# A change to a kernel

A Trainium2 kernel in raw Bass. Each change is traced through the code before it is run; then its result is given, and at the end why.

## The inputs

From the reference program:

~~~python
D_MODEL = 1024
BATCH = 1
SEQ = 512
DEPTH = 1
MIX_WIDTH = D_MODEL
A_HEADS = 4
A_DV = MIX_WIDTH // 2 // A_HEADS
A_DK = A_DV // 2
B_HEADS = 4
B_DV = MIX_WIDTH // 2 // B_HEADS
B_DK = B_DV // 2
A_QK = A_HEADS * A_DK
A_V = A_HEADS * A_DV
B_QK = B_HEADS * B_DK
B_V = B_HEADS * B_DV
GLA_RANK = 16
GLA_GATE_TEMP = 16.0
CONV_W = 3
D_FF = 2816
CHUNK = 64
EPS = 1e-6
IN_WIDTHS = (2 * A_QK, A_V, A_V, 4 * A_HEADS, B_QK, B_QK, B_V, B_V, 2 * GLA_RANK)
IN_COLS = 2 * A_QK + A_V + A_V + 4 * A_HEADS + B_QK + B_QK + B_V + B_V + 2 * GLA_RANK
DEPTH_2 = 2
N_EVEN = (DEPTH_2 + 1) // 2
N_ODD = DEPTH_2 // 2
MEM_LEN = 256
XA_HEADS = 4
XA_HEAD_DIM = D_MODEL // XA_HEADS
POOL_W = D_MODEL // 2
POOL_WINDOWS = (2, 4, 8, 16)
N_POOL_GROUPS = len(POOL_WINDOWS)
POOL_GROUP = POOL_W // N_POOL_GROUPS
CONV_W_2 = D_MODEL // 2
CONV_K = 31
MLA_HEADS = 16
QK_NOPE = 64
QK_ROPE = 32
V_HEAD = 64
Q_LORA = 384
KV_LORA = 256
ROPE_THETA = 10000.0
Q_BLOCK = 128
FFN_CONV_K = 3
NEG = -1e30
def setup_inputs(seed=0):
    out = dict(first_inputs(seed))
    for name, value in second_inputs(seed + 1).items():
        if name != "x":
            out[name + "_2"] = value
    return out
def setup_inputs(seed=0):
    import zlib
    import numpy as np
    out = dict(_drawn_inputs(seed))
    spreads = {}
    factors = {'mlstm_conv_b': 3.42,
     'gla_b': 8.0,
     'ffn_conv_b': 4.706,
     'norm_mix_g_2': 8.0,
     'norm_xa_g_2': 8.0,
     'norm_mem_g_2': 8.0,
     'norm_ffn_g_2': 8.0,
     'ffn_conv_b_2': 8.0,
     'pool_scale_2': 8.0,
     'conv_dw_b_2': 22.59,
     'conv_ln_g_2': 21.65,
     'conv_ln_b_2': 30.372,
     'mla_q_norm_g_2': 8.0,
     'mla_kv_norm_g_2': 8.0,
     'final_norm_g_2': 8.419}
    for name, (base, spread) in spreads.items():
        noise = np.random.default_rng([zlib.crc32(name.encode()), seed]).standard_normal(out[name].shape)
        drawn = base * np.exp(spread * noise) if base else spread * noise
        out[name] = __import__('jax').numpy.asarray(drawn.astype(out[name].dtype))
    for name, factor in factors.items():
        out[name] = (out[name] * factor).astype(out[name].dtype)
    return out
~~~

## The kernel

This version passes the check below. Parts that the changes do not touch are left out, as marked.

~~~python
import numpy as np
import concourse.bass as bass
from concourse import mybir
from contextlib import ExitStack
F32 = mybir.dt.float32
F32R = mybir.dt.float32r
I32 = mybir.dt.int32
ALU = mybir.AluOpType
ACT = mybir.ActivationFunctionType
AX = mybir.AxisListType
P = 128
S = 512
D = 1024
KD = D // P
NB = S // P
MEM = 256
# ... lines 17 to 19 left out
RING = 4
# ... lines 21 to 74 left out
SEQ = []
# ... lines 76 to 78 left out
    elif _n in ("a_v", "b_qk"):
# ... lines 80 to 91 left out
    elif _n in ("w_dq", "k_nope", "q_pe", "q_nope"):
# ... lines 93 to 95 left out
POS = {_key: _i for _i, _key in enumerate(SEQ)}
MEMORY = [POS[_n, _i] for _n in ("a_o", "b_r") for _i in range(4)]
GATES = len(MEMORY)
# ... lines 99 to 166 left out
TILE0, _at = {}, 0
for _n, _ in TILES:
    if _n not in TILE0:
        TILE0[_n] = _at
        _at += sum(len(_c) for _m, _c in TILES if _m == _n)
BANK, TURN, TILE_DONE = [0] * _at, [0] * _at, [None] * _at
# ... lines 173 to 182 left out
    elif _n in ("b_v", "q_pe") and _i < 3 or _n == "mla_v" and 4 <= _i < 7:
        _others += 1
        TILE_DONE[_t] = ("tile", _others)
    elif _n in ("a_v", "b_v", "q_pe"):
        TILE_DONE[_t] = ("unit", POS[_n, _count[_n] - 1] + 1)
    elif _n in ("mem_k0a", "mem_k0b"):
# ... lines 189 to 191 left out
    elif _n in _count:
# ... lines 193 to 197 left out
NORMS = ["mix_pre", "ffn_pre", "mem0", "mix2_0", "mem1", "xa0", "ffn2_0", "mix2_1", "xa1", "ffn2_1"]
# ... lines 199 to 208 left out
POSTS = {"post0": ("w_out", (("norm_b", 2), ("w_out", 6))), "post1": ("ff0_d2", (("ff0_d2", 2), ("ff0_d2", 5)))}
def key_tile(i):
    return TILE0["mem_k0a"] + i // 2 if i < 4 else TILE0["mem_k0b"] + i - 4
def program(nc, x_t, mem_t, positions, weights, pool_w, gla_w2, vecs, consts, masks, out):
    ctx = ExitStack()
    with ctx:
# ... lines 215 to 221 left out
        def sem(name):
            return ctx.enter_context(nc.semaphore(name))
        XT = at("XT", [P, KD, S])
        hn_at = place[0]
        hnH = at("hnH", [P, KD, S], F32R)
        hnL = at("hnL", [P, KD, S], F32R)
        act_at = place[0]
        actH = at("actH", [P, KD, S], F32R)
        actL = at("actL", [P, KD, S], F32R)
        mix_at = place[0]
        MIX = at("MIX", [P, KD, S])
# ... lines 233 to 244 left out
        ssq = at("ssq", [P, S])
        sq = at("sq", [P, 2, S])
# ... lines 247 to 257 left out
        Y = at("Y", [P, NB, 4, P], offset=o); o += 8256
# ... lines 259 to 263 left out
        decayed = (run0, run1)
        gateO = at("gateO", [P, 4, S], offset=o)
# ... lines 266 to 281 left out
        gateR = at("gateR", [P, 4, S], offset=mix_at)
        PM0 = at("PM0", [P, NB, S], offset=mix_at)
        PM = [PM0, PM1]
        fade1 = at("fade1", [P, 2, 2, S], offset=mix_at + 4 * KB2)
# ... lines 286 to 296 left out
        fades = at("fades", [P, 2, S], offset=o); o += 2 * KB2
# ... lines 298 to 356 left out
        def v(name, i=0):
            return VT[:, VEC[name] + i:VEC[name] + i + 1]
        def c(name, w=P):
            return CT[:, CONST[name]:CONST[name] + w]
        ident, ones, past, future = c("ident"), c("ones"), c("past"), c("future")
        upto, since, twice, neg_future = c("upto"), c("since"), c("twice"), c("neg_future")
        bank = [ctx.enter_context(nc.psum_tensor(f"bank{i}", [P, S], F32)) for i in range(8)]
# ... lines 364 to 367 left out
        tile_done = sem("tile_done")
# ... lines 369 to 374 left out
        hi_ready, hn_ready = sem("hi_ready"), sem("hn_ready")
        rstd_ready = sem("rstd_ready")
        v_step, a_step = sem("v_step"), sem("a_step")
        out_done = sem("out_done")
        named = {}
        def sig(name):
            if name not in named:
                named[name] = sem(name)
            return named[name]
        def tile_wait(eng, n):
            kind, count = TILE_DONE[n]
            eng.wait_ge(unit_done if kind == "unit" else tile_done, count)
        def gone_wait(eng, n):
            eng.wait_ge(evacuated[BANK[n]], TURN[n] + 1)
        def free(ins, n):
            ins.then_inc(evacuated[BANK[n]], 1)
        def psum(n):
            return bank[BANK[n]]
        def walk(t, rows, first, dims):
            a = t[rows, 0, 0:1]
            return bass.AP(a.tensor, a.offset + first, [list(a.ap[0])] + [d for d in dims if d[1] > 1])
# ... lines 396 to 408 left out
        NORM = {n: i for i, n in enumerate(NORMS)}
        WIDTH = {n: w for n, _, w in UNITS}
        COUNT = {n: k for n, k, _ in UNITS}
        LAST = {n: max(POS[n, i] for i in range(k)) + 1 for n, k, _ in UNITS}
        block = ctx.enter_context(nc.Block())
        runs = []
# ... lines 415 to 421 stand in the diff
        @block.sync
        def _(sp):
            def load(u, slot, w):
                sp.dma_start(raw[:, slot, 0:w], weights[u, :, 0:w]).then_inc(loaded[slot], 16)
            def exchange():
                for i in range(4):
                    gone_wait(sp, TILE0["a_qk"] + i)
                for pair in range(2):
                    for half in range(2):
                        sp.dma_start(qkO[64 - 64 * half:P - 64 * half, pair, :, :],
                                     qkA[64 * half:64 * half + 64, pair::2, :]).then_inc(sig("exchanged"), 16)
            for u0, n, w, kind, ahead in runs:
# ... lines 434 to 436 left out
                while i0 < n and (u0 + i0 < RING or (n - i0) % RING):
                    if u0 + i0 >= RING:
                        sp.wait_ge(split, u0 + i0 - RING + 1)
# ... lines 440 to 457 left out
        def _(pool):
# ... lines 459 to 462 left out
            def split_lead():
                pool.wait_ge(loaded[0], 16)
                src = raw[:, 0, 0:8 * 48].rearrange("p (k c) -> p k c", k=KD)
                hi, lo = (t[:, 0, 0:8 * 48].rearrange("p (k c) -> p k c", k=KD) for t in (wH, wL))
                parts = ((slice(0, 32), slice(16, 48)), (slice(32, 48), slice(0, 16)))
                for to, at_ in parts:
                    ins = nc.gpsimd.tensor_tensor(hi[:, :, to], src[:, :, at_],
                                                  nothing.unsqueeze(1).broadcast_to([P, KD, at_.stop - at_.start]), ALU.add)
                ins.then_inc(hi_split, 1)
                pool.wait_ge(hi_split, 1)
                for to, at_ in parts:
                    ins = nc.gpsimd.tensor_tensor(lo[:, :, to], src[:, :, at_], hi[:, :, to].bitcast(F32), ALU.subtract)
                ins.then_inc(split, 1)
            def split_unit(u, slot, turn, w):
# ... lines 477 to 480 left out
                nc.gpsimd.tensor_tensor(wL[:, slot, 0:w], raw[:, slot, 0:w], wH[:, slot, 0:w].bitcast(F32),
                                        ALU.subtract).then_inc(split, 1)
            def probabilities(h):
                for t, b, _, o in SCORE_AT:
                    probs = EM[:, h % 2, b, 0:(b + 1) * P]
                    if o != 2:
# ... lines 487 to 497 stand in the diff
                            slot = (u0 + j) % RING
                            pool.wait_ge(sig("memory_hi"), i * RING + (taken[0] + j + 1))
                            nc.gpsimd.tensor_tensor(wL[:, slot, 0:w], raw[:, slot, 0:w],
                                                    wH[:, slot, 0:w].bitcast(F32), ALU.subtract).then_inc(split, 1)
# ... lines 502 to 504 left out
                while i0 < n and (u0 + i0 < RING or (n - i0) % RING):
                    u = u0 + i0
# ... lines 507 to 520 left out
        def _(pe):
            mm = nc.tensor.matmul
            def claim(n):
                if TURN[n] > 0:
                    pe.wait_ge(evacuated[BANK[n]], TURN[n])
            def three(out_, aH, aL, bH, bL, first, last):
                mm(out_, aH, bH, start=first, stop=False)
                mm(out_, aH, bL, start=False, stop=False)
# ... lines 529 to 535 stand in the diff
                    if k == 0:
                        pe.wait_ge(split, u + 1)
                        claim(n)
                    cut = slice(k * P, k * P + P)
                    last = three(psum(n)[:, 0:cols], wH[:, u % RING, cut], wL[:, u % RING, cut],
                                 bH[:, k, :], bL[:, k, :], k == 0, k == kd - 1)
                    if k == kd - 1:
# ... lines 543 to 550 stand in the diff
                            part(i, k)
                    if at_ in after:
                        after[at_]()
            def project_natural(name, aH, aL, kd, blocks, tile0, u0, units, after={}):
                for i in range(units):
                    u = u0 + i
                    pe.wait_ge(split, u + 1)
                    ks = [k for k in (2 * i, 2 * i + 1) if k < kd]
# ... lines 559 to 570 left out
            def row_sums(n, norm, cols=S):
                pe.wait_ge(sq_used, SQ_END[norm])
                claim(n)
                mm(psum(n)[:, 0:cols], ones, ssq[:, 0:cols], start=True, stop=True).then_inc(tile_done, 1)
            def col_sums(n, norm, blocks=NB):
# ... lines 576 to 579 left out
                last.then_inc(tile_done, 1)
# ... lines 581 to 593 left out
            def feed_forward(f, norm):
                for t, chunks in enumerate(THIRDS):
                    if t == 0:
                        project(f"ff{f}_gu0", hnH, hnL, ready=lambda k: wait_hn(norm, k), lead=3 if f == 0 else 2,
                                after={3 if f == 0 else 1: lambda: row_sums(TILE0[f"row_sum_f{f}"], norm)})
                    else:
                        project(f"ff{f}_gu{t}", hnH, hnL)
                    project(f"ff{f}_d{t}", actH, actL, kd=chunks, lead=2,
                            after={3: lambda: row_sums(TILE0["mem_sums"], "mem", MEM)} if (f, t) == (0, 0) else {},
                            ready=lambda k: gone_wait(pe, TILE0[f"ff{f}_gu{t}"] + 2 * k + 1))
# ... lines 604 to 635 left out
            def cumulate():
# ... lines 637 to 640 left out
                for heads, tri in ((slice(0, 4), upto), (slice(4, 8), since)):
                    mm(sums[:, :, heads], tri, logf[:, :, heads], start=True, stop=False)
                    for apart in range(1, NB):
                        later, earlier = slice(apart, NB), slice(0, NB - apart)
                        to, src = (later, earlier) if heads.start == 0 else (earlier, later)
# ... lines 646 to 762 left out
            def turn_head(h):
# ... lines 764 to 768 left out
                last.then_inc(tile_done, 1)
            def head_sum(h):
# ... lines 771 to 773 left out
                mm(psum(n)[:, :], ones, sq[:, h % 2, :], start=True, stop=True).then_inc(tile_done, 1)
            for cc in range(2):
                for lev in range(10):
# ... lines 777 to 780 left out
                    elif lev > 1:
                        pe.wait_ge(sig("level_qk"), cc * 8 + lev - 1)
# ... lines 783 to 785 left out
                    for half in range(2 if lev == 9 else 1):
                        for hh in range(2):
                            claim(tile0 + (2 * hh + half if lev == 9 else hh))
                        for j in ((2 * half, 2 * half + 1) if lev == 9 else range(NB)):
                            for hh in range(2):
                                rows = slice(64 * hh, 64 * hh + 64)
                                n = tile0 + (2 * hh + half if lev == 9 else hh)
                                own = slice(j * P, j * P + P)
# ... lines 794 to 808 left out
                                if j == (2 * half + 1 if lev == 9 else NB - 1):
                                    last.then_inc(tile_done, 1)
                    if cc == 1 and lev in (1, 3, 5, 7):
                        turn_head(lev // 2)
                for hh in range(2):
# ... lines 814 to 824 left out
                    for j in range(NB):
                        to = slice(256, 512) if j < 2 else slice(0, 256)
                        last = mm(psum(n)[:, to], val[j], P2[:, hh, j, :], start=False, stop=(j == NB - 1))
                    last.then_inc(tile_done, 1)
            head_sum(0)
            head_sum(1)
            def mixed_ready(k):
                if k == 2:
                    head_sum(2)
                    head_sum(3)
                gone_wait(pe, TILE0["y_turn"] + k if k < 4 else TILE0["norm_b"] + k - 4)
# ... lines 836 to 844 stand in the diff
            post_sums("post1")
            for i in (1, 2, 3):
                memory_key(i)
            def cross_attention(l):
                norm = f"xa{l}"
                project(f"xq{l}", hnH, hnL, ready=lambda k: wait_hn(norm, k), lead=2,
                        after={1: lambda: row_sums(TILE0[f"row_sum_x{l}"], norm)})
                base = TILE0[f"xatt{l}"]
                def scores(h):
                    for pair in range(2):
# ... lines 855 to 862 left out
                        last.then_inc(tile_done, 1)
                def turn(h):
                    for pair in range(2):
# ... lines 866 to 872 left out
                        last.then_inc(tile_done, 1)
                def values(h):
                    gone_wait(pe, xtile(base, "t", h, 1))
                    for f in range(2):
# ... lines 877 to 881 left out
                        last.then_inc(tile_done, 1)
# ... lines 883 to 886 left out
                    if h > 0:
                        values(h - 1)
                turn(3)
# ... lines 890 to 896 stand in the diff
                n = TILE0["pool"] + g
                pe.wait_ge(sig("pooled"), g + 1)
                claim(n)
                mm(psum(n)[:, :], pwt[:, g, :], pooled[:, g, :], start=True, stop=True).then_inc(tile_done, 1)
            def memory_values(l, g, after={}):
                project_natural(f"mem_v{l}", memH[l], memL[l], KD, 2, TILE0[f"mem_v{l}"] + 2 * g,
                                POS[f"mem_v{l}", 4 * g], 4, after=after)
            def conv_mean():
# ... lines 905 to 909 left out
                mm(psum(n)[:, :], ones, ssq[:, :], start=False, stop=True).then_inc(tile_done, 1)
            def conv_variance():
# ... lines 912 to 916 left out
                last.then_inc(tile_done, 1)
# ... lines 918 to 921 left out
            project("mem_k1", memH[1], memL[1], cols=MEM, ready=lambda k: wait_hn("mem1", k), lead=2,
                    after={1: lambda: pool_group(1), 5: lambda: pool_group(2)})
# ... lines 924 to 1124 left out
        def _(act):
            step, nsq = [0], [0]
            run = nc.scalar.activation
            def link(ins):
                step[0] += 1
                ins.then_inc(a_step, 1)
                act.wait_ge(a_step, step[0])
# ... lines 1132 to 1154 left out
            def memory_high(i):
                u = MEMORY[i]
                act.wait_ge(loaded[u % RING], 16 * (u // RING + 1))
                act.wait_ge(unit_done, u - RING + 1)
                run(wH[:, u % RING, :], raw[:, u % RING, :], ACT.Copy).then_inc(sig("memory_hi"), 1)
# ... lines 1160 to 1207 left out
            def conv_middle(i):
                act.wait_ge(sig("qk_in"), i + 1)
                run(psum(TILE0["a_qk"] + i)[:, :], cpad[:, i % 2, 2:2 + S], ACT.Identity, bias=v("mconv_b", i),
                    scale=v("mconv_w", 3 * i + 1)).then_inc(sig("conv_mid"), 1)
# ... lines 1212 to 1231 left out
            free(run(guardC[:, :, :, :], psum(n)[:, 0:64].rearrange("p (d b h) -> p d b h", d=2, b=NB), ACT.Exp,
                     scale=-1.0), n)
            def first_values():
                act.wait_ge(sig("rcol_ready"), 1)
                for b in range(NB):
                    n = TILE0["a_v"] + b
                    tile_wait(act, n)
                    free(run(VA[:, b, :, 0:P], psum(n)[:, :].rearrange("p (h e) -> p h e", h=4), ACT.Copy,
                             scale=rcol[:, b:b + 1]), n)
            def decay(i):
# ... lines 1242 to 1246 left out
                for j in (range(NB - 1, -1, -1) if d == 0 else range(NB)):
                    diag = slice(j * P, j * P + P)
                    rest = slice(j * P + P, S) if d == 0 else slice(0, j * P)
                    own = aN[:, j, h + 4 * d:h + 4 * d + 1]
# ... lines 1251 to 1254 left out
            def first_fade(i):
                act.wait_ge(sig("log_a_made"), i + 1)
                run(fade1[:, 1 - i // 2, i % 2, :], zc[:, :], ACT.Exp, scale=1.0 / 16).then_inc(sig("first_fade"), 1)
# ... lines 1258 to 1267 left out
            for i in range(9):
# ... lines 1269 to 1274 left out
                elif i > 4:
# ... lines 1276 to 1282 left out
                    free(run(VB[:, i - 5, :], psum(n)[:, :], ACT.Copy, scale=rcol[:, i - 5:i - 4]), n)
            def key_copies(cc):
                gone_wait(act, TILE0["b_qk"] + 2 + cc)
                tile_wait(act, TILE0["nd7"] + 1 if cc else TILE0["s3"] + 3)
                run(decayed[cc][:, ::3, :], qkB[:, 1, cc, :].unsqueeze(1).broadcast_to([P, 2, S]), ACT.Copy)\
                    .then_inc(sig("keys_copied"), 1)
            def key_mix(cc, lev):
                h = 2 ** (lev - 1)
                act.wait_ge(sig("keys_wide"), cc * 8 + lev - 1)
# ... lines 1292 to 1298 stand in the diff
            for cc in range(2):
                for lev in range(1, 10):
                    if 2 <= lev <= 7:
# ... lines 1302 to 1307 stand in the diff
                        for h in (2 * lev - 4, 2 * lev - 3):
                            gone_wait(act, TILE0[f"nd{2 * h + 1}"])
                            gone_wait(act, TILE0[f"nd{2 * h + 1}"] + 1)
                            for b in range(NB):
                                run(sq[:, h % 2, b * P:b * P + P], Y[:, b, h, :], ACT.Square, accum_out=ysq[:, 4 * h + b:4 * h + b + 1])\
# ... lines 1313 to 1322 left out
                    if cc == 1 and lev in (3, 5, 7, 9):
                        h = (lev - 3) // 2
                        act.wait_ge(sig("head_out"), h + 1)
                        run(actH[:, h, :], psum(TILE0["y_turn"] + h)[:, :], ACT.Copy).then_inc(sig("y_hi"), 1)
# ... lines 1327 to 1338 left out
                for i in range(4):
                    gone_wait(act, TILE0[("a_o", "b_r")[cc]] + i)
                    gate = (gateO, gateR)[cc]
                    run(gate[:, i, :], gate[:, i, :], (ACT.Sigmoid, ACT.Silu)[cc]).then_inc(sig("gate_act"), 1)
# ... lines 1343 to 1347 left out
            def head_root(h):
# ... lines 1349 to 1351 left out
                run(psum(n)[:, :], psum(n)[:, :], ACT.Exp, scale=-0.5).then_inc(sig("head_root"), 1)
            def head_high(h):
                act.wait_ge(sig("head_out"), 4 + h + 1)
                run(actH[:, 4 + h, :], psum(TILE0["norm_b"] + h)[:, :], ACT.Copy).then_inc(sig("y_hi"), 1)
# ... lines 1356 to 1363 left out
            head_root(2)
            head_high(1)
            head_root(3)
# ... lines 1367 to 1372 stand in the diff
                n, first = TILE0[post], KD * list(POSTS).index(post)
                nc.scalar.preload_act_table_set("natural_log_exp_and_others")
                tile_wait(act, n)
                free(run(psum(n)[:, :], psum(n)[:, :], ACT.Ln, bias=v("eps"), scale=1.0 / D), n)
                gone_wait(act, n)
                run(psum(n)[:, :], psum(n)[:, :], ACT.Exp, scale=-0.5).then_inc(rstd_ready, 1)
                def new_square(c_):
                    act.wait_ge(sig("x_copied_back"), first + c_ + 1)
                    square(XT[:, c_, :], dst=MIX[:, c_, :])
                for c_ in range(KD):
# ... lines 1383 to 1392 stand in the diff
                post_chunk(n, m)
            post_norm("post0", "ffn_pre")
            act.dma_start(memT[:, :, :], mem_t.rearrange("(k p) m -> p k m", p=P)).then_inc(mem_in, 16)
            act.dma_start(posI[:, :], positions).then_inc(mem_in, 16)
# ... lines 1397 to 1407 stand in the diff
                n = TILE0["mem_k1"] + i if l else key_tile(i)
                tile_wait(act, n)
                if l == 0 and i < 4:
                    free(run(KT[0][:, 2 * (i // 2):2 * (i // 2) + 2, :],
                             psum(n)[:, :].rearrange("p (t m) -> p t m", t=2), ACT.Copy), n)
                else:
                    free(run(KT[l][:, i, :], psum(n)[:, 0:MEM], ACT.Copy), n)
            def memory_values(l, half):
# ... lines 1416 to 1419 left out
            def pool_take(g):
                n = TILE0["pool"] + g
                tile_wait(act, n)
                run(actH[:, g, :], psum(n)[:, :], ACT.Copy, scale=v("pool_scale", g)).then_inc(sig("pool_hi"), 1)
            def window_input(g):
                gone_wait(act, TILE0["pc_in"] + g)
# ... lines 1426 to 1429 left out
                run(window_bank(g)[:, :], upad[:, g, PADU:], ACT.Copy).then_inc(sig("window_copied"), 1)
            def window_copy(g, i):
                act.wait_ge(sig("windows"), SUM_COUNT[g, i - 1])
                run(win[g % 2][:, PADU:], window_bank(g)[:, :], ACT.Copy).then_inc(sig("window_copied"), 1)
            for i in (0, 2):
                memory_key(0, i)
            for c_ in range(4):
                act.wait_ge(sig("gate_scaled"), c_ + 1)
                n = TILE0["pc_in"] + 8 + c_
                if c_ >= 2:
                    gone_wait(act, TILE0["pc_in"] + 4 + c_ - 2)
# ... lines 1441 to 1445 left out
            for i in range(28):
# ... lines 1447 to 1454 left out
                if i == 6:
                    act.wait_ge(sig("conv31"), 2 * CONV_K)
                    act.wait_ge(unit_done, LAST["pc_in"])
# ... lines 1458 to 1475 left out
            run(meanb[:, :], psum(n)[:, :], ACT.Copy, scale=1.0 / S).then_inc(sig("mean_copied"), 1)
# ... lines 1477 to 1484 left out
            run(psum(n)[:, :], lnb[:, :], ACT.Exp, scale=-0.5).then_inc(sig("ln_root"), 1)
            run(rstd[:, :], lnb[:, :], ACT.Exp, scale=-0.5).then_inc(rstd_ready, 1)
# ... lines 1487 to 1656 left out
        def _(dve):
            step, nsq, nhn, nroot, nconv, posts = [0], [0], [0], [0], [0], [0]
            tt, ts, stt = nc.vector.tensor_tensor, nc.vector.tensor_scalar, nc.vector.scalar_tensor_tensor
            def link(ins):
                step[0] += 1
                ins.then_inc(v_step, 1)
                dve.wait_ge(v_step, step[0])
            def add_squares(first, cols=S, src=None):
                dve.wait_ge(sq_ready, nsq[0] + 1)
                s_ = sq[:, nsq[0] % 2, 0:cols] if src is None else src
                if first:
                    ins = nc.vector.tensor_copy(ssq[:, 0:cols], s_)
                else:
                    ins = tt(ssq[:, 0:cols], ssq[:, 0:cols], s_, ALU.add)
                ins.then_inc(sq_used, 1)
                nsq[0] += 1
                dve.wait_ge(sq_used, nsq[0])
            def low(dst, src, gain, hi):
                dve.wait_ge(hi_ready, nhn[0] + 1)
                stt(dst, src, gain, hi.bitcast(F32), ALU.mult, ALU.subtract).then_inc(hn_ready, 1)
# ... lines 1677 to 1684 left out
            def scaled(dst, n, rows=slice(0, P)):
                tile_wait(dve, n)
                free(tt(dst, psum(n)[rows, :], rstd[rows, :], ALU.mult), n)
            def convolve(pad, acc, left, right, w, q):
# ... lines 1689 to 1691 left out
                stt(acc, pad[:, right:right + S], v(w, 3 * q + 2), acc, ALU.mult, ALU.add).then_inc(sig("conv_done"), 1)
# ... lines 1693 to 1701 left out
            def feed_forward(f, next_norm):
# ... lines 1703 to 1707 left out
                for t, chunks in enumerate(THIRDS):
# ... lines 1709 to 1722 left out
                    for m in range(KD):
# ... lines 1724 to 1739 left out
                        if t == 2 and m > 0:
                            norm_chunk(next_norm, m - 1)
                if f == 0:
                    post_squares("ff0_d2", KD - 1)
                else:
                    norm_chunk(next_norm, KD - 1)
# ... lines 1746 to 1751 stand in the diff
                else:
                    free(tt(ssq[:, :], psum(n)[:, :], ssq[:, :], ALU.add), n)
                gone_wait(dve, n)
            def post_norm(post, gain, next_norm):
                first = KD * list(POSTS).index(post)
                root = psum(TILE0[post])[:, :]
                root_wait()
                for name, m in POSTS[post][1]:
# ... lines 1760 to 1770 stand in the diff
                    stt(fresh, fresh, v(gain, c_), XT[:, c_, :], ALU.mult, ALU.add).then_inc(sig("x_new"), 1)
                    if c_ > 0:
                        new_low(c_ - 1)
                new_low(KD - 1)
                for c_ in range(KD):
                    add_squares(c_ == 0, src=MIX[:, c_, :])
            for s_ in range(2):
                link(nc.vector.memset(cpad[:, s_, 0:2], 0.0))
# ... lines 1779 to 1784 left out
            for c_ in range(KD):
                dve.wait_ge(sq_ready, nsq[0] + 1)
                if c_ == 0:
                    ins = nc.vector.tensor_copy(bank[5][:, :], sq[:, 0, :])
                else:
                    ins = tt(bank[5][:, :] if c_ < KD - 1 else ssq[:, :], bank[5][:, :], sq[:, c_ % 2, :], ALU.add)
                ins.then_inc(sq_used, 1)
# ... lines 1792 to 1834 left out
            def weights(i):
                h, d = i // 2, i % 2
                gone_wait(dve, TILE0[f"max{i}"])
                for j in range(NB):
                    n = TILE0[f"s{h}"] + j
                    tile_wait(dve, n)
                    cols = slice(j * P, S) if d == 0 else slice(0, j * P + P)
# ... lines 1842 to 1846 left out
            def output_m(i):
# ... lines 1848 to 1851 left out
                for g in range(2):
                    tile_wait(dve, n + g)
                    ins = tt(dnm[:, d, 2 * g:2 * g + 2], sums(g), guardC[:, d, 2 * g:2 * g + 2, h + 4 * d], ALU.max)
                link(ins)
                for g in range(2):
                    own = dnm[:, d, 2 * g:2 * g + 2]
                    ins = stt(own, sums(g), -1.0, own, ALU.mult, ALU.max)
                link(ins)
                link(nc.vector.reciprocal(dni[:, d, :], dnm[:, d, :]))
                for b in range(NB):
                    src = psum(n + b // 2)[:, (b % 2) * (P + 1):(b % 2) * (P + 1) + P]
                    own = dni[:, d, b:b + 1]
                    if d == 0:
                        ins = ts(Y[:, b, h, :], src, own, None, ALU.mult)
                    else:
                        ins = stt(Y[:, b, h, :], src, own, Y[:, b, h, :], ALU.mult, ALU.add)
                    if b % 2:
                        free(ins, n + b // 2)
# ... lines 1870 to 1875 stand in the diff
                   ALU.mult).then_inc(sig("level_one"), 1)
            mask_max(0)
            for i in range(9):
                if i < 8:
                    weights(i)
                if i < 7:
# ... lines 1882 to 1887 stand in the diff
                    log_gate(i - 1)
                if i < 4:
                    n = TILE0["b_qk"] + i
                    tile_wait(dve, n)
                    free(stt(qkB[:, i // 2, i % 2, :], psum(n)[:, :], 0.125 if i < 2 else 1.0, rstd[:, :], ALU.mult,
# ... lines 1893 to 1922 stand in the diff
                    for hh in range(2):
                        n = TILE0[f"lev{cc}_{lev}"] + hh
                        tile_wait(dve, n)
                        src = psum(n)[:, :].rearrange("p (b t) -> p b t", b=NB)
                        if lev == 0:
                            free(tt(Pd[:, hh, :, :], src, twice.unsqueeze(1).broadcast_to([P, NB, P]), ALU.mult), n)
                        elif lev < 8:
                            gone_wait(dve, TILE0[f"lev{cc}_{lev - 1}"] + hh)
                            free(nc.vector.copy_predicated(
# ... lines 1932 to 1958 stand in the diff
                free(tt(actL[:, 4 + h, :], psum(n)[:, :], actH[:, 4 + h, :].bitcast(F32), ALU.subtract), n)
            for h in range(4):
                n = TILE0["norm_b"] + h
                dve.wait_ge(sig("head_root"), h + 1)
                dve.wait_ge(sig("gate_act"), 4 + h + 1)
                link(stt(psum(n)[:, :], YB[:, h, :], v("gnorm", h), psum(n)[:, :], ALU.mult, ALU.mult))
                tt(psum(n)[:, :], psum(n)[:, :], gateR[:, h, :], ALU.mult).then_inc(sig("head_out"), 1)
# ... lines 1966 to 1982 left out
            def glu_value(c_):
# ... lines 1984 to 1986 left out
                gone_wait(dve, TILE0["pc_in"] + 8 + c_)
# ... lines 1988 to 1992 left out
            def window_sum(g, i):
                shift = 2 ** i
                src = upad[:, g, :] if i == 0 else win[g % 2][:, :]
                to = window_bank(g)[:, :]
                dve.wait_ge(sig("window_copied"), COPY_COUNT[g, i])
                tt(to, to, src[:, PADU - shift:PADU + S - shift], ALU.add).then_inc(sig("windows"), 1)
            def window_mean(g):
# ... lines 2000 to 2005 left out
                tt(pooled[:, g, 0:16], to[:, 0:16], upad[:, g, PADU:PADU + 16], ALU.subtract).then_inc(sig("pooled"), 1)
            def tap(c_, k):
# ... lines 2008 to 2010 left out
                if k == 0:
                    dve.wait_ge(evacuated[BANK[n]], TURN[n])
                    ins = ts(psum(n)[:, :], glp[:, c_, 0:S], w, v("dw_b", c_), ALU.mult, ALU.add)
                else:
                    dve.wait_ge(sig("conv31"), count - 1)
                    ins = stt(psum(n)[:, :], glp[:, c_, k:k + S], w, psum(n)[:, :], ALU.mult, ALU.add)
                ins.then_inc(sig("conv31"), 1)
# ... lines 2018 to 2036 left out
            dve.wait_ge(unit_done, LAST["pc_in"])
# ... lines 2038 to 2055 left out
            for c_ in range(4):
                if c_ < 2:
                    ins = stt(cvb[:, c_, :], psum(TILE0["ln_mean"])[:, :], -1.0 / S, cvb[:, c_, :], ALU.mult, ALU.add)
# ... lines 2059 to 2264 left out
    a_qk, a_v, a_o, gates, b_q, b_k, b_v, b_r, b_lr = np.split(w_in, np.cumsum(widths)[:-1], axis=1)
# ... lines 2266 to 2311 left out
    cols = {
        "mix_pre": a["norm_mix_pre"][0], "mix_post": a["norm_mix_post"][0], "ffn_pre": a["norm_ffn_pre"][0],
        "ffn_post": a["norm_ffn_post"][0], "mix2_0": a["norm_mix_g_2"][0], "mix2_1": a["norm_mix_g_2"][1],
        "xa0": a["norm_xa_g_2"][0], "xa1": a["norm_xa_g_2"][1], "mem0": a["norm_mem_g_2"][0],
        "mem1": a["norm_mem_g_2"][1], "ffn2_0": a["norm_ffn_g_2"][0], "ffn2_1": a["norm_ffn_g_2"][1],
        "final": a["final_norm_g_2"], "mconv_b": a["mlstm_conv_b"][0], "mnorm": a["mlstm_norm"][0],
# ... lines 2318 to 2375 left out
~~~

## The check

Each version is built for the chip and then run in the instruction-level simulator with its race detector on. The run must end, and the outputs must be finite and agree with the reference within bounds. A version can fail by a data race, a semaphore race, a deadlock, NaN or inf, wrong values, a read of memory that it has not written, or a refusal by the build. The simulator fills memory that was never written with NaN and refuses most reads of bytes that still belong to an earlier tile.

## Change 1, to the kernel above

~~~diff
--- before.py
+++ after.py
@@ -415,7 +415,7 @@
         for u, (n, i) in enumerate(SEQ):
             w, ahead = WIDTH[n], UNIT0[n] + i - u
             kind = "memory" if u in MEMORY else ""
-            if runs and runs[-1][2:] == [w, kind, ahead] and u != POS["mla_o", 2]:
+            if runs and runs[-1][2:] == [w, kind, ahead] and u not in (POS["mla_o", 2], POS["ff0_gu0", RING]):
                 runs[-1][1] += 1
             else:
                 runs.append([u, 1, w, kind, ahead])
@@ -487,11 +487,20 @@
                         pool.wait_ge(sig("m_inverse"), 3 * h + t + 1)
                     nc.gpsimd.tensor_tensor(probs, probs, mst[:, h % 2, 8 + o:9 + o].broadcast_to([P, (b + 1) * P]),
                                             ALU.mult).then_inc(sig("m_probs"), 1)
+            def odd_low(c_):
+                pool.wait_ge(hi_ready, KD * NORM["ffn_pre"] + c_ + 1)
+                pool.wait_ge(sig("x_copied_back"), c_ + 1)
+                pool.wait_ge(hn_ready, KD * NORM["ffn_pre"] + c_)
+                nc.gpsimd.tensor_tensor(hnL[:, c_, :], MIX[:, c_, :], hnH[:, c_, :].bitcast(F32),
+                                        ALU.subtract).then_inc(hn_ready, 1)
             for u0, n, w, kind, _ in runs:
                 i0 = 0
                 if u0 == POS["mla_o", 2]:
                     for h in range(MLA_HEADS):
                         probabilities(h)
+                if u0 == POS["ff0_gu0", RING]:
+                    for c_ in range(1, KD, 2):
+                        odd_low(c_)
                 if kind == "memory":
                     with pool.Fori(0, n // RING) as i:
                         for j in range(RING):
@@ -529,7 +538,7 @@
                 return mm(out_, aL, bH, start=False, stop=last)
             def wait_hn(norm, k):
                 pe.wait_ge(hn_ready, KD * NORM[norm] + k + 1)
-            def project(name, bH, bL, kd=KD, cols=S, ready=None, after={}, lead=0, order=None):
+            def project(name, bH, bL, kd=KD, cols=S, ready=None, after={}, lead=0, order=None, late=0):
                 order = range(COUNT[name]) if order is None else order
                 def part(i, k):
                     u, n = POS[name, i], TILE0[name] + i
@@ -543,8 +552,11 @@
                         last.then_inc(unit_done, 1)
                 for k in range(kd if lead else 0):
                     ready(k)
-                    for i in order[:lead]:
+                    for i in order[:lead - 1 if k < late else lead]:
                         part(i, k)
+                    if k == late - 1:
+                        for k_ in range(late):
+                            part(order[lead - 1], k_)
                 for at_, i in enumerate(order):
                     if at_ >= lead:
                         for k in range(kd):
@@ -836,9 +848,11 @@
             project("w_out", actH, actL, ready=mixed_ready, lead=3)
             def post_sums(post):
                 n = TILE0[post]
-                gone_wait(pe, TILE0[POSTS[post][0]] + KD - 1)
+                gone_wait(pe, TILE0[POSTS[post][0]] + KD - 2)
                 claim(n)
-                mm(psum(n)[:, :], ones, ssq[:, :], start=True, stop=True).then_inc(tile_done, 1)
+                mm(psum(n)[:, :], ones, ssq[:, :], start=True, stop=False)
+                pe.wait_ge(sig("post_sq"), KD * (list(POSTS).index(post) + 1))
+                mm(psum(n)[:, :], ones, sq[:, 0, :], start=False, stop=True).then_inc(tile_done, 1)
             post_sums("post0")
             feed_forward(0, "ffn_pre")
             memory_key(0)
@@ -890,7 +904,7 @@
                 values(2)
                 values(3)
                 project(f"xo{l}", actH, actL, ready=lambda k: gone_wait(pe, xtile(base, "o", k // 2, k % 2)), lead=2)
-            project("pc_in", hnH, hnL, ready=lambda k: wait_hn("mix2_0", k), lead=3,
+            project("pc_in", hnH, hnL, ready=lambda k: wait_hn("mix2_0", k), lead=3, late=3,
                     order=[4, 8, 5, 9, 6, 10, 7, 11, 0, 1, 2, 3],
                     after={3: lambda: row_sums(TILE0["row_sum3"], "mix2_0")})
             def pool_group(g):
@@ -1292,7 +1306,17 @@
                 mixed = walk(decayed[cc], slice(0, P), 0, [[2 * h, S // (2 * h)], [3 * S + h, 2], [1, h]])
                 run(keyM[:, lev % 2, :].rearrange("p (n two h) -> p n two h", two=2, h=h), mixed, ACT.Copy)\
                     .then_inc(sig("keys_mixed"), 1)
+            def fade_copies(cc):
+                act.wait_ge(sig("fades"), cc + 1)
+                if cc:
+                    act.wait_ge(sig("level_qk"), 8)
+                else:
+                    gone_wait(act, TILE0["nd7"])
+                for i, part in enumerate((slice(0, 256), slice(256, S - 4))):
+                    run(bank[4 + i][:, :].rearrange("p (d n) -> p d n", d=2)[:, :, 0:part.stop - part.start],
+                        fades[:, :, part], ACT.Copy).then_inc(sig("fades_in"), 1)
             key_copies(0)
+            fade_copies(0)
             memory_high(2)
             memory_high(3)
             key_copies(1)
@@ -1302,6 +1326,8 @@
                         key_mix(cc, lev)
                     if cc == 0 and lev in (4, 6, 8) or (cc, lev) == (1, 2):
                         memory_high(4 + (lev // 2 - 2 if cc == 0 else 3))
+                    if (cc, lev) == (0, 9):
+                        fade_copies(1)
                     if cc == 0 and lev in (2, 3):
                         if lev == 3:
                             act.wait_ge(sig("y_sums"), 8)
@@ -1367,6 +1393,10 @@
             head_high(2)
             head_high(3)
             def post_chunk(n, m):
+                if m == KD - 1:
+                    run(sq[:, 0, :], psum(n)[:, :], ACT.Square).then_inc(sig("post_sq"), 1)
+                    free(run(MIX[:, m, :], psum(n)[:, :], ACT.Copy), n)
+                    return
                 run(MIX[:, m, :], psum(n)[:, :], ACT.Copy).then_inc(sig("post_copied"), 1)
                 run(psum(n)[:, :], psum(n)[:, :], ACT.Square).then_inc(sig("post_sq"), 1)
             def post_norm(post, next_norm):
@@ -1383,10 +1413,15 @@
                     act.wait_ge(sig("x_new"), first + c_ + 1)
                     fresh = fresh_bank(post, c_)
                     high(hnH[:, c_, :], fresh, v(next_norm, c_))
+                    if first == 0 and c_ % 2:
+                        run(MIX[:, c_, :], fresh, ACT.Copy, scale=v(next_norm, c_))
                     run(XT[:, c_, :], fresh, ACT.Copy).then_inc(sig("x_copied_back"), 1)
-                    if c_ > 0:
+                    if first and c_ > 0:
                         new_square(c_ - 1)
-                new_square(KD - 1)
+                for c_ in range(0 if first == 0 else KD - 1, KD):
+                    if first == 0 and c_ % 2:
+                        act.wait_ge(hn_ready, KD * NORM[next_norm] + c_ + 1)
+                    new_square(c_)
             for m in range(KD):
                 n = TILE0["w_out"] + m
                 tile_wait(act, n)
@@ -1397,11 +1432,10 @@
             act.dma_start(pwt[:, :, :], pool_w.rearrange("g c d -> c g d")).then_inc(mem_in, 16)
             feed_forward(0)
             for m in range(KD):
-                if 4 <= m < 7:
+                if m >= 4:
                     memory_high(GATES + m - 4)
                 act.wait_ge(sig("post_sum"), m + 1)
                 post_chunk(TILE0["ff0_d2"] + m, m)
-            memory_high(GATES + 3)
             post_norm("post1", "mix2_0")
             row_root(TILE0["row_sum3"])
             def memory_key(l, i):
@@ -1746,6 +1780,8 @@
             def post_squares(name, m):
                 n = TILE0[name] + m
                 posts[0] += 1
+                if m == KD - 1:
+                    return
                 dve.wait_ge(sig("post_sq"), posts[0])
                 if m == 0:
                     free(nc.vector.tensor_copy(ssq[:, :], psum(n)[:, :]), n)
@@ -1760,11 +1796,18 @@
                     gone_wait(dve, TILE0[name] + m)
                 def new_low(c_):
                     dve.wait_ge(sig("x_copied_back"), first + c_ + 1)
+                    if post == "post0" and c_ % 2:
+                        nhn[0] += 1
+                        return
+                    dve.wait_ge(hn_ready, nhn[0])
                     low(hnL[:, c_, :], fresh_bank(post, c_), v(next_norm, c_), hnH[:, c_, :])
                 for c_ in range(KD):
                     fresh = fresh_bank(post, c_)
-                    dve.wait_ge(sig("post_copied"), first + c_ + 1)
-                    if c_ > 1:
+                    if c_ < KD - 1:
+                        dve.wait_ge(sig("post_copied"), (KD - 1) * (first // KD) + c_ + 1)
+                    else:
+                        gone_wait(dve, TILE0[POSTS[post][0]] + c_)
+                    if c_ > 1 and not (post == "post0" and c_ % 2):
                         dve.wait_ge(hn_ready, nhn[0])
                     tt(fresh, MIX[:, c_, :], root, ALU.mult).then_inc(sig("post_scaled"), 1)
                     dve.wait_ge(sig("post_scaled"), first + c_ + 1)
@@ -1870,6 +1913,19 @@
             def log_gate(i):
                 dve.wait_ge(sig("softplus_a"), i + 1)
                 stt(zc[:, :], zb[:, :], 0.0, zc[:, :], ALU.min, ALU.subtract).then_inc(sig("log_a_made"), 1)
+            def fade_at(lev):
+                return S - 2 * (S >> lev - 1)
+            def next_fade(cc, lev):
+                if (cc, lev) == (1, 1):
+                    dve.wait_ge(sig("fades_in"), 2)
+                src = fade1[:, :, cc, :] if lev == 1 else fades[:, :, fade_at(lev):fade_at(lev) + (S >> lev - 1)]
+                two = src.rearrange("p d (n two) -> p d n two", two=2)
+                ins = tt(fades[:, :, fade_at(lev + 1):fade_at(lev + 1) + (S >> lev)], two[:, :, :, 0], two[:, :, :, 1],
+                         ALU.mult)
+                if lev < 7:
+                    link(ins)
+                else:
+                    ins.then_inc(sig("fades"), 1)
             def level_one(cc):
                 dve.wait_ge(sig("first_fade"), 4)
                 tt(decayed[cc][:, 1:3, :], qkB[:, 0, cc, :].unsqueeze(1).broadcast_to([P, 2, S]), fade1[:, :, cc, :],
@@ -1882,6 +1938,10 @@
                     mask_max(i + 1)
                 if i == 8:
                     level_one(0)
+                if i == 7:
+                    dve.wait_ge(sig("first_fade"), 4)
+                    for lev in range(1, 8):
+                        next_fade(0, lev)
                 if i >= 1:
                     output_m(i - 1)
                 if 1 <= i <= 4:
@@ -1893,30 +1953,28 @@
                              ALU.mult), n)
             dve.wait_ge(sig("level_masks"), 16)
             for cc in range(2):
-                def faded(lev):
-                    if lev == 1:
-                        return fade1[:, :, cc, :]
-                    return fades[:, :, S - 2 * (S >> lev - 1):S - (S >> lev - 1)]
                 def level_widen(lev):
-                    half, every = 2 ** (lev - 1), slice(0, P)
+                    half = 2 ** (lev - 1)
                     for hh in range(2):
                         tile_wait(dve, TILE0[f"lev{cc}_{lev}"] + hh)
                     if lev == 1:
                         dve.wait_ge(sig("keys_copied"), cc + 1)
+                    elif lev == 2:
+                        dve.wait_ge(sig("fades_in"), 2 * cc + 2)
+                    if lev == 1:
+                        by, apart = fade1[:, :, cc, :], 2 * S
                     else:
-                        dve.wait_ge(sig("fades"), cc * 7 + lev - 1)
-                    src = faded(lev)
-                    def widen(first, across, fade, apart):
-                        own = walk(decayed[cc], every, first, [[2 * half, S // (2 * half)], [across + half, 2], [1, half]])
-                        a = src[:, fade, 1:2]
-                        by = bass.AP(a.tensor, a.offset, [list(a.ap[0]), [2, S // (2 * half)], [apart * src.ap[1][0] - 1, 2]]
-                                     + ([[0, half]] if half > 1 else []))
-                        return tt(own, own, by, ALU.mult)
-                    widen(0, 3 * S, 1, -1).then_inc(sig("keys_wide"), 1)
+                        at_ = fade_at(lev) % 256
+                        by = bank[4 if lev == 2 else 5][:, :].rearrange("p (d n) -> p d n", d=2)[:, :, at_:]
+                        apart = 256
+                    def widen(first, across, d, other):
+                        dims, n = [[2 * half, S // (2 * half)], [across + half, 2], [1, half]], S // (2 * half)
+                        own, a = walk(decayed[cc], slice(0, P), first, dims), by[:, d, 1:2]
+                        factor = bass.AP(a.tensor, a.offset, [list(a.ap[0]), [2, n], [(other - d) * apart - 1, 2]]
+                                         + ([[0, half]] if half > 1 else []))
+                        return tt(own, own, factor, ALU.mult)
+                    widen(0, 3 * S, 1, 0).then_inc(sig("keys_wide"), 1)
                     widen(S, S, 0, 1).then_inc(sig("level_qk"), 1)
-                    if lev < 8:
-                        two = src.rearrange("p d (n two) -> p d n two", two=2)
-                        tt(faded(lev + 1), two[:, :, :, 0], two[:, :, :, 1], ALU.mult).then_inc(sig("fades"), 1)
                 def level_take(lev):
                     if cc > 0 and lev == 0:
                         tile_wait(dve, TILE0["o0"] + 1)
@@ -1932,27 +1990,26 @@
                                 Pd[:, hh, :, :], MASK[:, lev - 1, :].unsqueeze(1).broadcast_to([P, NB, P]), src), n)
                 level_take(0)
                 for lev in range(1, 10):
-                    if lev in (3, 5, 7, 9):
-                        i = (lev - 3) // 2
-                        scaled((gateO, gateR)[cc][:, i, :], TILE0[("a_o", "b_r")[cc]] + i)
+                    h = (lev - 2) // 2
+                    if lev % 2 == 0:
+                        scaled((gateO, gateR)[cc][:, h, :], TILE0[("a_o", "b_r")[cc]] + h)
+                    n = TILE0["y_turn"] + h
+                    if cc == 1 and lev % 2 == 0:
+                        tile_wait(dve, n)
+                        dve.wait_ge(sig("gate_act"), h + 1)
+                        stt(psum(n)[:, :], psum(n)[:, :], v("mnorm", h), gateO[:, h, :], ALU.mult, ALU.mult)\
+                            .then_inc(sig("head_out"), 1)
+                    elif cc == 1 and lev > 1:
+                        dve.wait_ge(sig("y_hi"), h + 1)
+                        free(tt(actL[:, h, :], psum(n)[:, :], actH[:, h, :].bitcast(F32), ALU.subtract), n)
                     if lev < 9:
                         level_widen(lev)
                     if lev < 8:
                         level_take(lev)
+                    if cc == 0 and lev < 8:
+                        next_fade(1, lev)
                     if (cc, lev) == (0, 9):
                         level_one(1)
-                    if cc == 1 and lev in (2, 4, 6, 8):
-                        h = lev // 2 - 1
-                        n = TILE0["y_turn"] + h
-                        tile_wait(dve, n)
-                        dve.wait_ge(sig("gate_act"), h + 1)
-                        stt(psum(n)[:, :], psum(n)[:, :], v("mnorm", h), gateO[:, h, :], ALU.mult, ALU.mult)\
-                            .then_inc(sig("head_out"), 1)
-                    if cc == 1 and lev in (3, 5, 7, 9):
-                        h = (lev - 3) // 2
-                        n = TILE0["y_turn"] + h
-                        dve.wait_ge(sig("y_hi"), h + 1)
-                        free(tt(actL[:, h, :], psum(n)[:, :], actH[:, h, :].bitcast(F32), ALU.subtract), n)
             def head_low(h):
                 n = TILE0["norm_b"] + h
                 dve.wait_ge(sig("y_hi"), 4 + h + 1)
~~~

### Trace

1. Hunks in order.
 - `runs` now also breaks at `POS["ff0_gu0", RING]`.
 - Pool gains `odd_low`, which writes odd `hnL` chunks and increments `hn_ready`.
 - `project` gains `late`; `pc_in` passes `late=3`.
 - `post_sums` becomes two accumulating matmuls, the second over `sq[:, 0, :]`.
 - ACT gains `fade_copies` (writes `bank[4]`, `bank[5]`; semaphore `fades_in`), a special last chunk in `post_chunk`, odd gained copies into `MIX`, and delayed squares for post0.
 - `memory_high(GATES + 3)` moves ahead of the wait on `post_sum` 8.
 - DVE skips the last `post_squares`, skips odd lows in post0, builds the fades earlier with `next_fade`, widens from PSUM, and moves the gate and head work by about a level.

2. Run break. The else branch appends a fresh run at that unit, so both SP and Pool see `u0 == POS["ff0_gu0", RING]`. Their remainder loop `(n - i0) % RING` accepts any length. Before `odd_low`, Pool splits `ff0_gu0` units 0 to 3. Those slots need only `w_out` units to be finished. PE's lead of 3 uses units 0, 1, 2, all split beforehand, so Pool is not stuck behind PE.

3. Does sharing `hn_ready` between DVE and Pool make a semaphore race? `NORM["ffn_pre"]` is 1, so the base is 8.
 - Chunk 0: DVE raises it to 9.
 - Chunk 1: Pool waits `hn_ready` ≥ 9 and makes 10.
 - Chunk 2: DVE has `nhn` = 10 after the skip and runs `dve.wait_ge(hn_ready, nhn[0])` before its low, making 11.
 - Chunk 7: Pool waits 15 and makes 16.
 
 The next DVE increment belongs to a later norm. Before it, DVE runs `add_squares` for all eight chunks. ACT's square of chunk 7 waits `KD * NORM[next_norm] + c_ + 1` = 16. Every increment is therefore ordered by a wait on the one before it.

4. Data of `odd_low`. `MIX[:, c_]` is written by ACT after `x_new`, which follows DVE's `tt(fresh, MIX...)` read. The next ACT instruction raises `x_copied_back`, and Pool waits for it; the Trainium skill describes ScalarE as strict FIFO. The value is `fresh * gain` minus `hnH`, which is the same low part. The later square overwrites odd `MIX` only after `hn_ready` shows Pool finished. Operands are all SBUF, so Pool is allowed.

5. Fresh-bank reuse. Odd chunk 3 no longer waits on `hn_ready`. Its bank, shared with chunk 1 if the two entries of `POSTS` alternate, is then read only by ACT. `new_low(1)` still runs `dve.wait_ge(sig("x_copied_back"), first + c_ + 1)` before returning, and it precedes iteration 3. Even chunk 4 waits `nhn` = 11, after low(2).

6. Last post chunk. ACT squares chunk 7 into `sq[:, 0, :]`, increments `post_sq` to 8 (16 for post1), copies to `MIX`, and frees the tile.
 - DVE returns from `post_squares` for 7, so there is one free for that tile, not two.
 - `post_copied` now counts 7 per post; the waits use `(KD - 1) * (first // KD) + c_ + 1`, giving 1..7 and 8..14. Chunk 7 uses `gone_wait`.
 - PE waits tile 6 gone (`ssq` complete), then `post_sq` 8 or 16, with `start=False` on the second matmul into the same columns, so it accumulates.
 - Could `sq[:, 0]` still be read by `head_sum(2)`? That matmul precedes the completion of `w_out` on PE, and ACT waits for tile 7 of `w_out`; matmuls complete in order.

7. Moved `memory_high`. For m = 7 ACT waits for `loaded` and `unit_done` rather than first waiting on `post_sum` 8. If its unit is four after the last `ff0_d2` unit, `post_sum` 8 needed that unit too. The exact `SEQ` is left out, but nothing printed makes that unit need ACT's chunk 7.

8. `late=3`, `lead=3`. At k = 0, 1 only two units run; at k = 2 two units run, and then the third does k 0, 1, 2; from k = 3 all three run. Each part occurs once and `start` remains at k = 0. With the default 0, `k < late` is never true and `k == -1` never holds.

9. Fade indices. `fade_at(2)` = 0 with 256 entries; `fade_at(3)` = 256 with 128; `fade_at(8)` = 504 with 4. The end is 508 = S - 4. Bank 4 receives 2×256 fp32 and bank 5 2×252, each within 2 KiB. At level 8, `504 % 256` = 248 with 4 entries. The step for d = 1 is -257, landing on d = 0 column 0; for d = 0 it is +255, landing on d = 1 column 0. Level 1 uses `apart` = 2·S, the stride of `fade1`. DVE reads one PSUM tensor, which is legal.

10. Fade ordering. The `next_fade` levels 1..6 are linked; level 7 raises `fades` to 1, then 2. ACT waits `cc + 1`. DVE overwrites for cc = 1 only after `fades_in` 2. The second copy waits `level_qk` 8, so cc 0's widens have read the banks. Level 2 waits `fades_in` 2 or 4. No cycle appears: cc 1's fades are made inside DVE's cc 0 loop.

11. Are banks 4 and 5 free at those times? The first copy waits only `gone_wait(act, TILE0["nd7"])`. In `output_m`, the pair n, n+1 is freed separately, n at b = 1 and n+1 at b = 3. If n+1 sits in bank 4 or 5, ACT could collide with DVE. The bank table is left out, as are the banks of the level, gate and `y_turn` tiles. This remains open, as does whether `fades` overlays something live at i = 7.

12. Does the earlier wait on `first_fade` 4 at i = 7 hang? `log_gate(3)` falls at i = 4 on DVE, so the input exists. The place of ACT's `first_fade(3)` is left out.

13. Moved gate and head work. At cc 1, level 2, DVE waits `y_turn` 0; PE issues `turn_head(0)` after level 1's matmuls, before needing more from widen 2. `gate_act` 1..4 comes from ACT's cc 0 tail. At level 3 DVE waits `y_hi` 1; ACT first runs `key_mix(1, 3)`, needing `keys_wide` 10, which widen 2 supplied. At level 2 the gate tile may at latest depend on widen 1 if PE emits it by level 2's matmuls; those lines are left out, though `turn_head` follows the same odd levels.

14. Weighing. The printed counts, orders and shapes all close. The riskiest new access is ACT writing `bank[4]` and `bank[5]` outside the tile accounting; the printed lines that guard it are `gone_wait(act, TILE0["nd7"])` and `act.wait_ge(sig("level_qk"), 8)`, with the bank map unseen. A pass is forecast, with a data race there the main alternative.

Verdict before the run: it passes the check (chance of passing: 66 in 100).

### Result

The version passed the check. It also gave the right result on a Trainium2 chip.

## Why change 1 passed

A near version failed with a data race:

~~~text
RaceCondition: Single-core race (core 0)
WRITE(fades_109) without proper synchronization with prior op READ(fades_109) which is Activation instruction #131, but this WRITE is only synchronized with Activation instructions through #130.
Prior Instruction I-12237 : ACT Activation wait:S[evacuated5]>=10 out=[dt.float32@bank4_set:[[512, 128], [1, 512]]] in=[dt.float32@fades_109_set:[[1024, 128], [512, 2], [1, 256]], 0, 1, 0] func=ActivationFunctionType.Copy  update:S[fades_in]++1
[cut]
~~~

From that version to this one:

~~~diff
--- before.py
+++ after.py
@@ -1917,4 +1917,6 @@
                 return S - 2 * (S >> lev - 1)
             def next_fade(cc, lev):
+                if (cc, lev) == (1, 1):
+                    dve.wait_ge(sig("fades_in"), 2)
                 src = fade1[:, :, cc, :] if lev == 1 else fades[:, :, fade_at(lev):fade_at(lev) + (S >> lev - 1)]
                 two = src.rearrange("p d (n two) -> p d n two", two=2)
~~~

`fades` is one buffer used for both `cc`. ACT's `fade_copies(0)` reads `fades[:, :, 0:256]` into `bank[4]` and then columns 256 to 508 into `bank[5]`. While DVE is still in the `cc` 0 loop, `next_fade(1, lev)` rebuilds the buffer. At `lev` 1 it writes columns 0 to 256, the same bytes. The line that keeps this right is `dve.wait_ge(sig("fades_in"), 2)`, since both copies increment `fades_in`.

No printed wait before it does that job. `level_widen(1)` waits `keys_copied`, raised by `key_copies(0)`, which ACT issues before `fade_copies(0)`. `level_widen(2)` waits `fades_in` 2, but runs after `next_fade(1, 1)`.

The near version lacked only that wait. Its message names the prior read: an ACT Copy of `fades_109` shaped 2 by 256 into `bank4`, updating `fades_in`, which is the first copy of `fade_copies(0)`. DVE was synchronized only through Activation #130, one short of #131. The writer is not named; likely it is `next_fade(1, 1)`. The deciding rule, from the message, is that a write needs synchronization with the other engine's earlier read; the Trainium skill likewise says engines meet only through semaphores.

The trace in hindsight. Step 10 decided it: "DVE overwrites for cc = 1 only after `fades_in` 2" is the line the near version lacked. Step 14 ranked the `bank[4]` and `bank[5]` writes as riskier, and those rested on a bank map that is left out.

False: step 11, "The first copy waits only `gone_wait(act, TILE0["nd7"])`". It also waits `act.wait_ge(sig("fades"), cc + 1)`, a value of 1.

The message's `evacuated5` ties `nd7`'s first tile to bank 5. The pass leaves no reported conflict on either bank, nor a hang, for the doubts in steps 11 to 13. Steps 2, 5, 7, 11, 12 and 13 leaned in part on left-out lines.

To carry over. When one engine's chain fills a buffer that a second engine copies out, and the first engine rebuilds it for the next round, check that a wait that covers the copies (here, one on their own semaphore) stands before the first rebuilding write, not just before the first use of the copies.
